# A change to a kernel

A Trainium2 kernel in raw Bass. Each change is traced through the code before it is run; then its result is given, and at the end why.

## The inputs

From the reference program:

~~~python
D_MODEL = 1024
BATCH = 1
SEQ = 512
DEPTH = 1
PLE_DIM = 256
D_FF = 2816
MLA_HEADS = 8
MLA_NOPE = 64
MLA_ROPE = 32
MLA_QK = MLA_NOPE + MLA_ROPE
MLA_V = 64
MLA_Q_RANK = 256
MLA_KV_RANK = 128
ROPE_THETA = 10000.0
DIFF_HEADS = 4
DIFF_QK = 64
DIFF_V = 2 * DIFF_QK
MIX_WIDTH = MLA_HEADS * MLA_V + DIFF_HEADS * DIFF_V
IN_SIZES = (MLA_Q_RANK, MLA_KV_RANK, MLA_ROPE,
            DIFF_HEADS * 2 * DIFF_QK, DIFF_HEADS * 2 * DIFF_QK, DIFF_HEADS * DIFF_V)
N_IN = sum(IN_SIZES)
IN_OFFSETS = [int(v) for v in np.cumsum(IN_SIZES)[:-1]]
Q_BLOCK = 128
EPS = 1e-6
CHUNK = 64
N_META = 16
HEAD_DIM = 64
ROPE_DIM = HEAD_DIM // 4
ROPE_THETA_2 = 500000.0
SB_HEADS = 8
DSA_HEADS = 8
KV_LATENT = 128
NOPE_DIM = HEAD_DIM - ROPE_DIM
IDX_HEADS = 8
IDX_DIM = 64
TOPK_MAX = 256
N_GROUPS = 4
EXP_PER_GROUP = 8
N_EXPERTS = N_GROUPS * EXP_PER_GROUP
TOP_E = 2
D_EXPERT = 512
EXPERT_BLOCK = 128
NORM_EPS = 1e-6
SB_W = SB_HEADS * HEAD_DIM
DSA_W = DSA_HEADS * HEAD_DIM
def setup_inputs(seed=0):
    out = dict(first_inputs(seed))
    for name, value in second_inputs(seed + 1).items():
        if name != "x":
            out[name + "_2"] = value
    return out
def setup_inputs(seed=0):
    import zlib
    import numpy as np
    out = dict(_drawn_inputs(seed))
    spreads = {}
    factors = {'g_ffn1': 2.9,
     'g_q_lat': 8.0,
     'g_kv_lat': 4.904,
     'g_mla_q': 8.0,
     'g_mla_k': 7.337,
     'g_diff_q': 3.609,
     'g_diff_k': 3.032,
     'g_diff_sub': 3.057,
     'g_ffn2': 3.96,
     'g_ple_in': 6.951,
     'b_ple_gate': 6.067,
     'g_ple_out': 3.373,
     'norm_mix_g_2': 3.454,
     'b_group_2': 48.168,
     'b_router_2': 41.064,
     'norm_final_g_2': 8.1,
     'norm_ffn_g_2': 8.0}
    for name, (base, spread) in spreads.items():
        noise = np.random.default_rng([zlib.crc32(name.encode()), seed]).standard_normal(out[name].shape)
        drawn = base * np.exp(spread * noise) if base else spread * noise
        out[name] = __import__('jax').numpy.asarray(drawn.astype(out[name].dtype))
    for name, factor in factors.items():
        out[name] = (out[name] * factor).astype(out[name].dtype)
    return out
~~~

## The kernel

This version passes the check below. Parts that the changes do not touch are left out, as marked.

~~~python
from contextlib import ExitStack
import numpy as np
import concourse.bass as bass
from concourse import mybir
from concourse.bass import ds
F32 = mybir.dt.float32
I32 = mybir.dt.int32
U32 = mybir.dt.uint32
ALU = mybir.AluOpType
ACT = mybir.ActivationFunctionType
AX = mybir.AxisListType.X
P = 128
D = 1024
PLE_STAGE = 9
KD = D // P
S1 = 512
META = 16
S2 = S1 + META
# ... lines 19 to 24 stand in the diff
HEAD_SCALE = 64 ** -0.5
LAMBDA_INIT = 0.2
TOPK = 128
# ... lines 28 to 32 left out
class Geometry:
    def __init__(self, tokens, cuts):
        self.T, self.cuts, self.n = tokens, cuts, tokens // cuts
    def psum(self, PS, bank, lo=0, hi=P):
        if self.cuts == 1:
            return PS[lo:hi, bank, 0:self.n]
        return PS[lo:hi, bank:bank + 2, 0:self.n]
    def row(self, ap):
        if self.cuts == 1:
            return ap
        return ap.rearrange("p (c n) -> p c n", c=2)
    def matmul(self, nc, PS, bank, lhsT, rhs, start, stop, lo=0, m=P):
        for c in range(self.cuts):
            last = nc.tensor.matmul(PS[lo:lo + m, bank + c, 0:self.n], lhsT,
                                    rhs[:, c * self.n:(c + 1) * self.n], start=start, stop=stop)
        return last
G1 = Geometry(S1, 1)
G2 = Geometry(S2, 2)
# ... lines 51 to 53 left out
    def after(self, k=1):
        self.n += k
        return self.n
class Ring:
# ... lines 58 to 68 left out
    def loop_over(self, count, dmas=1):
        for s in range(2):
            self.loads[s] += 16 * dmas * count
# ... lines 72 to 78 stand in the diff
         ("router_bias", 36), ("lambda_q1", 64), ("lambda_k1", 64), ("lambda_q2", 64), ("lambda_k2", 64))
def gain_columns(inputs):
    def columns(a, times=1):
# ... lines 82 to 88 left out
    bias = np.concatenate([np.asarray(inputs["b_group_2"])[0], np.asarray(inputs["b_router_2"])[0]])
    got["router_bias"] = np.tile(bias[None], (P, 1))
    for n, _ in GAINS[-4:]:
        got[n] = np.tile(np.asarray(inputs[n]).reshape(1, 64), (P, 1))
    return np.concatenate([got[n] for n, _ in GAINS], axis=1)
def constants():
# ... lines 95 to 126 left out
    u = np.arange(896) - 384
    c["c_dist"] = np.abs(p[:, None] - u[None, :]).astype(f)
    c["c_slope"] = np.tile(-(2.0 ** (-8.0 * np.arange(1, 5) / 4)).astype(f)[None], (P, 1))
    t = np.arange(640)
# ... lines 131 to 136 stand in the diff
    c["c_g4"] = np.tile((4 - np.arange(4)).astype(f)[None], (P, 1))
    c["c_g8"] = np.tile((8 - np.arange(8)).astype(f)[None], (P, 1))
    e = np.arange(EXPERTS)
    c["c_pair0"] = np.tile((e % BASE).astype(f)[None], (P, 1))
# ... lines 141 to 144 left out
def program(nc, I, out, dbg=None, stop=99):
    ctx = ExitStack()
    with ctx:
        HT0, XN0, WS0, CONST0 = 0, 4224, 8448, 14592
        WORK0, WORDS = 16512, 53200
        M = ctx.enter_context(nc.sbuf_tensor("M", [P, WORDS], F32))
        PS = ctx.enter_context(nc.psum_tensor("PS", [P, 8, 512], F32))
        def at(off, *shape, rows=(0, P), dt=None):
            size = int(np.prod(shape))
            assert off + size <= WORDS, (off, size)
            ap = M[rows[0]:rows[1], off:off + size]
            if dt is not None:
                ap = ap.bitcast(dt)
            if len(shape) == 2:
                return ap.rearrange("p (a b) -> p a b", b=shape[1])
            if len(shape) == 3:
                return ap.rearrange("p (a b c) -> p a b c", b=shape[1], c=shape[2])
            return ap
        hT = at(HT0, KD, S2)
        h1 = hT[:, :, META:S2]
        xnT = at(XN0, KD, S2)
# ... lines 166 to 173 left out
        C = {n: const(w) for n, w in SHAPE_CONSTS}
# ... lines 175 to 177 left out
        ident = C["ident"]
# ... lines 179 to 189 left out
        def stage(eng, name):
            n = stage_no[name] = stage_no.get(name, 0) + 1
            eng.drain().then_inc(stage_done, 1)
            eng.wait_ge(stage_done, WORKERS * n)
# ... lines 194 to 197 left out
        def sems(*names):
            return [sem(n) for n in names]
        small_tiles = sem("small_tiles")
        def before_small(pe, w):
            if w < P:
                pe.sem_inc(small_tiles, 1)
# ... lines 204 to 206 left out
        credits = [(w_used[0], 1), (w_used[1], 1), (tp_free, 2), (ffh_ready, 2), (acc_free, 2)]
# ... lines 208 to 211 left out
        def after(e, s, k=1):
# ... lines 213 to 231 left out
        def norm_dve(dve, G, src, gain, dest=None, signal=True):
# ... lines 233 to 425 left out
        def job_pe(pe, jobs, n, end_chunk=None):
# ... lines 427 to 491 left out
        def v_act(act, dest, n=S1):
# ... lines 493 to 602 left out
            def scores(i, k, j):
                if j == 0:
                    pe.wait_ge(head_in, i * 2 + (k + 1))
                if isinstance(i, int) and i == 0 and k == 0 and j < 2:
                    pass
                else:
                    pe.wait_ge(p_ready, i * 8 + (4 * k + j))
                nc.tensor.matmul(PS[:, j % 2, :], Qs[0:96, k, j * P:(j + 1) * P], KT[0:96, ds(i * 2 + k, 1), :]
                                 if not isinstance(i, int) else KT[0:96, 2 * i + k, :],
                                 start=True, stop=True).then_inc(s_ready, 1)
# ... lines 613 to 680 left out
            def scores(i, k, j):
                if j == 0:
                    pe.wait_ge(d_in, i * 2 + (k + 1))
                if isinstance(i, int) and i == 0 and k == 0 and j < 2:
                    pass
                else:
                    pe.wait_ge(d_b, i * 16 + (2 * (4 * k + j - 1) + 1))
                for m in range(2):
                    rows = slice(64 * m, 64 * m + 64)
                    nc.tensor.matmul(PS[:, 2 * (j % 2) + m, :], Qs[rows, k, j * P:(j + 1) * P], Ks[rows, k, :],
                                     start=True, stop=True).then_inc(d_s, 1)
            def body(i, final):
                for k in range(2):
                    for j in range(4):
                        if j < 3:
                            scores(i, k, j + 1)
                        pe.wait_ge(d_pn, i * 8 + (4 * k + j + 1))
                        pe.wait_ge(d_copied, i * 8 + (4 * k + j + 1))
                        for t in range(4):
                            last = nc.tensor.transpose(PS[:, 4 + j % 2, t * P:(t + 1) * P],
                                                       P1[:, j % 2, t * P:(t + 1) * P], ident)
                        last.then_inc(d_pt, 1)
                        if j == 3 and not (final and k == 1):
                            scores(i if k == 0 else i + 1, 1 - k, 0)
                    pe.wait_ge(d_ofree, i * 2 + (k + 1))
                    pe.wait_ge(d_copied, i * 8 + (4 * k + 6))
                    for t in range(4):
                        last = nc.tensor.matmul(PS[:, 6, :], Vs[:, k, t * P:(t + 1) * P],
                                                PT[:, k, t * S1:(t + 1) * S1], start=t == 0, stop=t == 3)
                    last.then_inc(d_done, 1)
# ... lines 711 to 919 left out
        QB, KB = at(WORK0 + 7840, 4, S2), at(WORK0 + 9952, 4, S2)
        VB = at(WORK0 + 12064, 5, S1)
        QI, KI = at(WORK0 + 14624, 4, S2), at(WORK0 + 16736, S2)
        CKV, KR = at(WORK0 + 17264, S2), at(WORK0 + 17792, S2)
        WI = at(WORK0 + 18320, 5, 8)
        MB = at(WORK0 + 18400, 5, S2)
        YA, YB = at(WORK0 + 21040, 4, S2), at(WORK0 + 23152, 4, S2)
        cidk = at(WORK0 + 25264, S2)
        SCR = WORK0 + 25792
        R1, R2, R3 = at(SCR, 2, S2), at(SCR + 1056, 2, S2), at(SCR + 2112, 2, S2)
        KIW, KRW, CKVW = at(SCR + 3168, KD, P), at(SCR + 4192, KD, P), at(SCR + 5216, KD, P)
        WIW, WUK, WUV = at(SCR + 6240, KD, 8), at(SCR + 6304, 4 * P), at(SCR + 6816, S1)
# ... lines 932 to 936 left out
        c_out, r_x, r_rot, r_out, v2_ready, v2_free = sems("c_out", "r_x", "r_rot", "r_out", "v2_ready", "v2_free")
        ck_ready, ck_out = sems("ck_ready", "ck_out", )
# ... lines 939 to 943 left out
        def proj2_sp(sp):
# ... lines 945 to 965 left out
            for c in range(2):
                s, ready, use = ring.chunk()
# ... lines 968 to 973 stand in the diff
            with pe.Fori(0, 4) as i:
# ... lines 975 to 1007 left out
            for c in range(2):
                s, ready, use = ring.chunk()
                pe.wait_ge(w_ready[s], ready)
                for t, (lo, w) in enumerate(TOK_TILES):
                    k = after("pe", v2_free)
                    pe.wait_ge(v2_free, k)
                    for a in range(KD):
                        last = nc.tensor.matmul(PS[0:w, 2 + (k - 1) % 2, 0:256], xnT[:, a, lo:lo + w],
# ... lines 1016 to 1033 stand in the diff
                pe.wait_ge(b_free, pair + 1)
                G2.matmul(nc, PS, 4 + 2 * (pair % 2), WUK[:, pair * P:(pair + 1) * P], CKV, True, True).then_inc(b_ready, 1)
        def proj2_act(act):
            ring = rings["act"]
            with act.Fori(0, 4) as i:
                for k in range(2):
                    s, ready, use = ring.looped(i, k)
                    act.wait_ge(w_used[s], use + 1)
                    nc.scalar.activation(G2.row((KA if k else QA)[:, ds(i, 1), :].rearrange("p a n -> p (a n)")),
                                         G2.psum(PS, 2 * k), ACT.Copy,
                                         scale=1.0 if k else HEAD_SCALE).then_inc(c_out, 1)
            ring.loop_over(4)
            with act.Fori(0, 4) as i:
                for k in range(2):
                    s, ready, use = ring.looped(i, k)
                    act.wait_ge(w_used[s], use + 1)
                    nc.scalar.activation(G2.row(R1[:, k, :]), G2.psum(PS, 2 * k), ACT.Copy).then_inc(r_x, 1)
            ring.loop_over(4)
            for k in range(2):
                act.wait_ge(ck_ready, k + 1)
                nc.scalar.activation(G2.row(R1[:, k, :]), G2.psum(PS, 2 * k), ACT.Copy).then_inc(r_x, 1)
            act.wait_ge(ck_ready, 3)
# ... lines 1056 to 1063 stand in the diff
                nc.scalar.activation(dest, PS[0:w, 2 + (k - 1) % 2, 0:n], ACT.Copy).then_inc(v2_free, 1)
        def rope2_dve(dve, k, wait, dest):
            dve.wait_ge(r_rot, wait)
            nc.vector.tensor_tensor(G2.row(R2[:, k, :]), G2.psum(PS, 4 + 2 * k), G2.row(sin2), ALU.mult)
            nc.vector.tensor_tensor(R3[:, k, :], R1[:, k, :], cos2, ALU.mult)
            dve.drain()
            nc.vector.tensor_tensor(dest, R2[:, k, :] if len(dest.shape) == 2 else R2[:, k:k + 1, :],
                                    R3[:, k, :] if len(dest.shape) == 2 else R3[:, k:k + 1, :],
                                    ALU.add).then_inc(r_out, 1)
        def proj2_dve(dve):
# ... lines 1074 to 1080 left out
            for k, dest in enumerate((KR, KI)):
                rope2_dve(dve, k, 8 + k + 1, dest)
            ring.chunk(), ring.chunk()
            dve.drain()
            for pair in range(4):
# ... lines 1086 to 1091 stand in the diff
        nones = at(SCR + 7504, P)
        t_in, t_done, t_z, t_ln, t_sp, t_zc, t_a, t_ofree = sems("t_in", "t_done", "t_z", "t_ln", "t_sp",
                                                                      "t_zc", "t_a", "t_ofree")
        credits += [(t_done, 1), (t_ofree, 1)]
        ORDER = (4, 3, 2, 1, 0)
        STEPS = [(k, kt) for k in range(2) for kt in ORDER]
        def spans(kt, lo=None):
# ... lines 1099 to 1108 left out
        def stick_pe(pe):
# ... lines 1110 to 1119 left out
            with pe.Fori(0, 4) as i:
                pe.wait_ge(t_in, i + 1)
                z(i, 0)
                for s, (k, kt) in enumerate(STEPS):
# ... lines 1124 to 1127 left out
                    bank = 2 * (s % 2)
# ... lines 1129 to 1154 left out
        def stick_pool(pool):
            with pool.Fori(0, 4) as i:
                pool.wait_ge(t_done, i * 2 + 1)
                nc.gpsimd.tensor_copy(Qp.rearrange("p (a n) -> p a n", a=1), QA[:, ds(i, 1), :])
                nc.gpsimd.tensor_copy(Kp.rearrange("p (a n) -> p a n", a=1), KA[:, ds(i, 1), :])
                nc.gpsimd.tensor_copy(Vp[:, 0:4, :], VA[:, 0:4, ds(i * P, P)])
                nc.gpsimd.tensor_copy(Vp[0:16, 4:5, :], VA[0:16, 4:5, ds(i * P, P)])
                pool.drain().then_inc(t_in, 1)
# ... lines 1163 to 1192 left out
        def stick_dve(dve):
            nc.vector.memset(nones, -1.0)
            dve.drain()
            with dve.Fori(0, 4) as i:
                for s, (k, kt) in enumerate(STEPS):
# ... lines 1198 to 1214 left out
                    elif kt == 3:
                        nc.vector.tensor_copy(SS[:, 0, lo:S2], SPT[:, s % 2, lo:S2])
                        dve.drain()
                        nc.vector.tensor_tensor(SS[0:16, 0, 512:528], SS[0:16, 0, 512:528], SS[0:16, 1, 512:528], ALU.add)
                    elif kt > 0:
                        new, old = (kt + 1) % 2, kt % 2
                        nc.vector.tensor_copy(SS[:, new, lo:lo + P], SPT[:, s % 2, lo:lo + P])
# ... lines 1222 to 1385 stand in the diff
        credits += [(m_sig, 2), (m_t, 4)]
# ... lines 1387 to 1456 left out
        def out_act(act):
            for n, (t, lo, w, half) in enumerate(HN_JOBS):
                act.wait_ge(hn_ready, n + 1)
                nc.scalar.activation(HN[0:w, t, 512 * half:512 * half + 512], PS[0:w, n % 2, :], ACT.Copy).then_inc(hn_free, 1)
# ... lines 1461 to 1465 left out
        def mix2_pool(pool):
# ... lines 1467 to 1495 stand in the diff
        RG0 = WS0
        XT_, HH, HTT = at(RG0, D), at(RG0 + 2048, S1), at(RG0 + 3072, S1)
        SG2, GROW = at(RG0 + 4096, S1), at(RG0 + 5120, D)
        XG, YO = at(HT0, D), at(HT0 + 2048, D)
# ... lines 1500 to 1532 left out
        rw_in, ss_set, rs5, un_ready, u_stored = sems("rw_in", "ss_set", "rs5", "un_ready", "u_stored")
        ut_ready, ut_out, lg_ready = sems("ut_ready", "ut_out", "lg_ready", )
        ge_in, ge_out, ex_in, ex_out = sems("ge_in", "ge_out", "ex_in", "ex_out")
        e_onehot, e_counted, slots_ready, buf_ready = sems("e_onehot", "e_counted", "slots_ready", "buf_ready")
        w1_in, w3_in, w2_in = ([sem(f"{n}{k}") for k in range(2)] for n in ("w1_in", "w3_in", "w2_in"))
        g_in, y_st = sems("g_in", "y_st")
        x_tp, x_cp, h_one, h_done, h_silu, h_mul, h_tp, h_cp, y_done, y_cp = sems(
            "x_tp", "x_cp", "h_one", "h_done", "h_silu", "h_mul", "h_tp", "h_cp", "y_done", "y_cp")
        comb_in, frs, fout = [sem(f"comb_in{t}") for t in range(5)], sem("frs"), sem("fout")
# ... lines 1542 to 1551 stand in the diff
            pool.drain()
            for c in range(2):
                lo = (BASE + 8 * c) * P
                pool.dma_start(y_dram[lo:lo + 8 * P, :].rearrange("(c p) d -> p c d", p=P),
                               ZERO.unsqueeze(1).to_broadcast([P, 8, D])).then_inc(y_zeroed, 16)
# ... lines 1557 to 1596 left out
                    nc.tensor.matmul(PS[:, 0, 32 * t:32 * t + 32], C["before"] if b == t else ones, ES[:, b, :],
                                     start=b == 0, stop=b == t)
# ... lines 1599 to 1723 left out
        def experts_sp(sp):
# ... lines 1725 to 1745 left out
            with sp.Fori(0, last) as i:
                pair(i + (BASE - 1), [sp.value_load(EBI[0:1, k, ds(i, 1)], min_val=0, max_val=EXPERTS - 1)
# ... lines 1748 to 1754 stand in the diff
                nc.gpsimd.tensor_copy(IDX, BT[:, b:b + 1] if isinstance(b, int) else BT[:, ds(b, 1)])
                pool.drain()
                nc.gpsimd.indirect_dma_start(
                    out=XG, out_offset=None, in_=u_dram,
                    in_offset=bass.IndirectOffsetOnAxis(ap=IDX.bitcast(U32), axis=0)).then_inc(g_in, 16)
# ... lines 1760 to 1764 left out
        def experts_pe(pe):
            def transpose_rows(gathered):
# ... lines 1767 to 1773 stand in the diff
                    last = nc.tensor.matmul(PS[ROWS * k:ROWS * k + ROWS, bank, :],
# ... lines 1775 to 1789 left out
                last.then_inc(h_done, 1)
# ... lines 1791 to 1797 stand in the diff
                for k in range(2):
# ... lines 1799 to 1825 left out
        def experts_dve(dve):
# ... lines 1827 to 1833 left out
            def turned(i):
                dve.wait_ge(h_tp, i + 1)
                nc.vector.tensor_copy(HTT, PS[:, 4, :]).then_inc(h_cp, 1)
# ... lines 1837 to 1981 left out
    I = {n: nc.dram_tensor(n, a.shape, F32, kind="ExternalInput").ap() for n, a in arrays.items()}
# ... lines 1983 to 1999 left out
~~~

## The check

Each version is built for the chip and then run in the instruction-level simulator with its race detector on. The run must end, and the outputs must be finite and agree with the reference within bounds. A version can fail by a data race, a semaphore race, a deadlock, NaN or inf, wrong values, a read of memory that it has not written, or a refusal by the build. The simulator fills memory that was never written with NaN and refuses most reads of bytes that still belong to an earlier tile.

## Change 1, to the kernel above

~~~diff
--- before.py
+++ after.py
@@ -19,6 +19,8 @@
 FF = 2816
 FT = FF // P
 TOK_TILES = [(0, 128), (128, 128), (256, 128), (384, 128), (512, 16)]
+TAIL0 = S2 - 32
+KEYS = (144, 272, 400, S2, S2)
 EPS = 1e-6
 BIG = 1e30
 MLA_SCALE = 96 ** -0.5
@@ -72,7 +74,7 @@
             self.uses[s] += count
 SHAPE_CONSTS = (("ident", P), ("tri", P), ("before", P), ("strict", P), ("negdiag", P), ("bd64", P), ("bd32", P),
                 ("rot32", P), ("rot64", P), ("iota", P), ("slope", 4), ("cidq", 5), ("tokid", 5), ("valid", 5),
-                ("g4", 4), ("g8", 8), ("pair0", 32), ("half0", 32))
+                ("g4", 4), ("g8", 8), ("pair0", 32), ("half0", 32), ("bd16", 8))
 GAINS = (("g_ffn1", 8), ("g_mix", 8), ("g_ffn2", 8), ("g_ple_in", 8), ("b_ple_gate", 8), ("g_ple_out", 8),
          ("norm_mix_g_2", 8), ("g_q_lat", 2), ("g_kv_lat", 1), ("g_diff_sub", 1), ("g_diff_q", 1), ("g_diff_k", 1),
          ("mla_q_nope", 1), ("mla_q_rope", 1), ("mla_k_nope", 1), ("mla_k_rope", 1),
@@ -131,6 +133,8 @@
     cid = np.where(t < META, 0, 1 + (t - META) // 64).astype(f)
     c["c_cidk"] = np.tile(cid[None, :S2], (P, 1))
     c["c_cidq"] = cid.reshape(5, P).T.copy()
+    c["c_cidq"][:, 4] = cid[TAIL0 + p % 32]
+    c["c_bd16"] = (p[:, None] // 16 == np.arange(8)[None, :]).astype(f)
     c["c_tokid"] = (t.reshape(5, P).T - S2).astype(f).copy()
     c["c_valid"] = (t.reshape(5, P).T < S2).astype(f).copy()
     c["c_iota"] = np.tile(np.arange(P, dtype=f)[None], (P, 1))
@@ -968,6 +972,20 @@
                 sp.wait_ge(w_used[s], use)
                 sp.dma_start(slot(s, 0, KD, 256), w2cols(OFF["va"] + 256 * c, 256)).then_inc(w_ready[s], 16)
         SMALL_IN = 16 * 11
+        VBD, CKM = at(SCR + 9300, S1), at(SCR + 9172, P)
+        QTAIL = at(SCR + 8660, 4, P)
+        V_TILES = [(CKV[:, META + P * t:META + P * t + P], P) for t in range(4)]
+        V_TILES += [(CKV[:, 0:META], META), (CKM, P)]
+        V2_JOBS = 10 + 5 + len(V_TILES)
+        tails_set, = sems("tails_set")
+        def proj2_pool(pool):
+            pool.wait_ge(ck_out, 1)
+            nc.gpsimd.tensor_copy(CKM.rearrange("p (h m) -> p h m", h=8), over(CKV[:, 0:META], 8)).then_inc(tails_set, 1)
+            pool.wait_ge(r_out, 12)
+            for i in range(4):
+                nc.gpsimd.tensor_copy(QTAIL[:, i, :].rearrange("p (m r) -> p m r", m=4), over(QI[:, i, TAIL0:S2], 4))
+        def over(ap, a):
+            return ap.unsqueeze(1).to_broadcast([ap.shape[0], a, ap.shape[1]])
         def proj2_pe(pe):
             ring = rings["pe"]
             pe.wait_ge(xn_ready, after("pe", xn_ready, KD))
@@ -1016,18 +1034,20 @@
                                                 slot(s, 0, KD, 256)[:, a, :], start=a == 0, stop=a == KD - 1)
                     last.then_inc(v2_ready, 1)
                 pe.drain().then_inc(w_used[s], 1)
-            for t, (lo, w) in enumerate(TOK_TILES):
+            for t in range(5):
                 k = after("pe", v2_free)
                 pe.wait_ge(v2_free, k)
-                for a in range(KD):
-                    last = nc.tensor.matmul(PS[0:w, 2 + (k - 1) % 2, 0:8], xnT[:, a, lo:lo + w], WIW[:, a, :],
-                                            start=a == 0, stop=a == KD - 1)
+                for m in range(4 if t == 4 else 1):
+                    to, lo, w = (slice(32 * m, 32 * m + 32), TAIL0, 32) if t == 4 else (slice(0, P), t * P, P)
+                    for a in range(KD):
+                        last = nc.tensor.matmul(PS[to, 2 + (k - 1) % 2, 0:8], xnT[:, a, lo:lo + w], WIW[:, a, :],
+                                                start=a == 0, stop=a == KD - 1)
                 last.then_inc(v2_ready, 1)
-            pe.wait_ge(ck_out, 1)
-            for t, (lo, w) in enumerate(TOK_TILES):
+            pe.wait_ge(tails_set, 1)
+            for lhsT, w in V_TILES:
                 k = after("pe", v2_free)
                 pe.wait_ge(v2_free, k)
-                nc.tensor.matmul(PS[0:w, 2 + (k - 1) % 2, :], CKV[:, lo:lo + w], WUV, start=True,
+                nc.tensor.matmul(PS[0:w, 2 + (k - 1) % 2, :], lhsT, WUV, start=True,
                                  stop=True).then_inc(v2_ready, 1)
             pe.wait_ge(r_out, 12)
             for pair in range(4):
@@ -1056,8 +1076,8 @@
             nc.scalar.activation(G2.row(CKV), G2.psum(PS, 0), ACT.Copy).then_inc(ck_out, 1)
             ring.chunk(), ring.chunk()
             jobs = [(w, VA[0:w, t, 256 * c:256 * c + 256], 256) for c in range(2) for t, (lo, w) in enumerate(TOK_TILES)]
-            jobs += [(w, WI[0:w, t, :], 8) for t, (lo, w) in enumerate(TOK_TILES)]
-            jobs += [(w, VB[0:w, t, :], S1) for t, (lo, w) in enumerate(TOK_TILES)]
+            jobs += [(P, WI[:, t, :], 8) for t in range(5)]
+            jobs += [(w, (VB[0:w, t, :] if t < 5 else VBD), S1) for t, (lhsT, w) in enumerate(V_TILES)]
             for w, dest, n in jobs:
                 k = after("act", v2_ready)
                 act.wait_ge(v2_ready, k)
@@ -1086,6 +1106,11 @@
                 dve.wait_ge(b_ready, pair + 1)
                 nc.vector.tensor_tensor(G2.row(KB[:, pair, :]), G2.psum(PS, 4 + 2 * (pair % 2)), G2.row(KR),
                                         ALU.add).then_inc(b_free, 1)
+            dve.wait_ge(v2_free, 2 + V2_JOBS)
+            by_head = VBD.rearrange("p (h d) -> p h d", h=8)
+            nc.vector.tensor_tensor(by_head, by_head, bc(C["bd16"], 64), ALU.mult)
+        def bc(ap, n):
+            return ap.unsqueeze(len(ap.shape)).to_broadcast(list(ap.shape) + [n])
         Qp, Kp, Vp = at(SCR, S2), at(SCR + 528, S2), at(SCR + 1056, 5, P)
         EX, SPT, SS = at(SCR + 1696, 2, S2), at(SCR + 2752, 2, S2), at(SCR + 3808, 2, S2)
         AT = at(SCR + 4864, 5, S2)
@@ -1222,164 +1247,237 @@
                         nc.vector.tensor_tensor(SS[:, new, lo + P:S2], SS[:, old, lo + P:S2], SPT[:, s % 2, lo + P:S2],
                                                 ALU.add)
                     dve.drain()
-        Qj, WIj = at(SCR, 4, P), at(SCR + 512, 16)
-        RL, SC, WK = at(SCR + 528, 2, S2), at(SCR + 1584, S2), at(SCR + 2112, S2)
-        NB, M8 = at(SCR + 2640, S2), at(SCR + 3168, 8)
-        x_in, x_free, x_s, x_r, x_acc = sems("x_in", "x_free", "x_s", "x_r", "x_acc")
-        credits += [(x_free, 1), (x_r, 2), (x_acc, 2)]
-        def index_pool(pool, j, w):
-            pool.wait_ge(x_free, j + 1)
-            if isinstance(j, int):
-                nc.gpsimd.tensor_copy(Qj[:, :, 0:w], QI[:, :, j * P:j * P + w])
-                nc.gpsimd.tensor_copy(WIj[0:w, 0:8], WI[0:w, j, :])
-                nc.gpsimd.tensor_copy(WIj[0:w, 8:9], C["cidq"][0:w, j:j + 1])
-            else:
-                nc.gpsimd.tensor_copy(Qj, QI[:, :, ds(j * P, P)])
-                nc.gpsimd.tensor_copy(WIj[:, 0:8].rearrange("p (a n) -> p a n", a=1), WI[:, ds(j, 1), :])
-                nc.gpsimd.tensor_copy(WIj[:, 8:9], C["cidq"][:, ds(j, 1)])
-            pool.drain().then_inc(x_in, 1)
-        def index_pe(pe, j, w):
-            pe.wait_ge(x_in, j + 1)
-            for h in range(8):
+        RL, SC, WK = at(SCR, 4, S2), at(SCR + 2112, S2), at(SCR + 2640, S2)
+        NB, M8 = at(SCR + 3168, 2, S2), at(SCR + 4224, 8)
+        x_s, x_r, x_acc = sems("x_s", "x_r", "x_acc")
+        X_UNITS = [(j, h) for j in range(5) for h in range(8)]
+        def key_chunks(n):
+            return [(0, n)] if n <= 512 else [(0, n // 2), (n // 2, n // 2)]
+        def by_chunk(ap, n):
+            return ap if n <= 512 else ap.rearrange("p (c n) -> p c n", c=2)
+        def chunk_banks(bank, n):
+            return PS[:, bank, 0:n] if n <= 512 else PS[:, bank:bank + 2, 0:n // 2]
+        def index_pe(pe):
+            for n, (j, h) in enumerate(X_UNITS):
                 rows = slice(64 * (h % 2), 64 * (h % 2) + 64)
-                pe.wait_ge(x_r, j * 8 + (h + 1))
-                before_small(pe, w)
-                for c in range(2):
-                    last = nc.tensor.matmul(PS[0:w, 2 * (h % 2) + c, 0:264], Qj[rows, h // 2, 0:w],
-                                            KI[rows, 264 * c:264 * c + 264], start=True, stop=True)
+                if n >= 4:
+                    pe.wait_ge(x_r, n - 3)
+                q = QI[rows, h // 2, j * P:(j + 1) * P] if j < 4 else QTAIL[rows, h // 2, :]
+                for c, (lo, w) in enumerate(key_chunks(KEYS[j])):
+                    last = nc.tensor.matmul(PS[:, 2 * (n % 4) + c, 0:w], q,
+                                            KI[rows, lo:lo + w], start=True, stop=True)
                 last.then_inc(x_s, 1)
-        def index_act(act, j, w):
-            for h in range(8):
-                act.wait_ge(x_s, j * 8 + (h + 1))
-                act.wait_ge(x_acc, j * 8 + (h + 1))
-                nc.scalar.activation(G2.row(RL[0:w, h % 2, :]), G2.psum(PS, 2 * (h % 2), 0, w), ACT.Relu).then_inc(x_r, 1)
-        def index_dve(dve, j, w):
-            dve.wait_ge(x_in, j + 1)
-            nc.vector.tensor_scalar(NB[0:w], cidk[0:w], WIj[0:w, 8:9], -BIG, ALU.is_gt, ALU.mult)
-            for h in range(8):
-                dve.wait_ge(x_r, j * 8 + (h + 3))
+        def index_act(act):
+            for n, (j, h) in enumerate(X_UNITS):
+                act.wait_ge(x_s, n + 1)
+                if n >= 4:
+                    act.wait_ge(x_acc, n - 3)
+                nc.scalar.activation(by_chunk(RL[:, n % 4, 0:KEYS[j]], KEYS[j]), chunk_banks(2 * (n % 4), KEYS[j]),
+                                     ACT.Relu).then_inc(x_r, 1)
+        def index_dve(dve):
+            for n, (j, h) in enumerate(X_UNITS):
+                keys = KEYS[j]
+                sc, wk, nb = SC[:, 0:keys], WK[:, 0:keys], NB[:, j % 2, 0:keys]
                 if h == 0:
-                    nc.vector.tensor_scalar(SC[0:w], RL[0:w, 0, :], WIj[0:w, 0:1], None, ALU.mult).then_inc(x_acc, 1)
+                    nc.vector.tensor_scalar(nb, cidk[:, 0:keys], C["cidq"][:, j:j + 1], -BIG, ALU.is_gt, ALU.mult)
+                    dve.drain()
+                dve.wait_ge(x_r, n + 1)
+                nc.vector.scalar_tensor_tensor(sc, RL[:, n % 4, 0:keys], WI[:, j, h:h + 1], nb if h == 0 else sc,
+                                               ALU.mult, ALU.add).then_inc(x_acc, 1)
+                dve.drain()
+                if h < 7:
+                    continue
+                for r in range(TOPK // 8):
+                    src = wk if r else sc
+                    nc.vector.max(M8, src)
+                    dve.drain()
+                    nc.vector.match_replace(out=wk, in_to_replace=M8, in_values=src, imm_value=-3e38)
+                    dve.drain()
+                nc.vector.tensor_tensor(wk, wk, sc, ALU.is_equal)
+                dve.drain()
+                nc.vector.scalar_tensor_tensor(MB[:, j, 0:keys], wk, -BIG, nb, ALU.mult, ALU.add)
+        PX = [at(WORK0 + 1056, 8, S2), at(SCR, 8, S2)]
+        PTX, OS, MT = at(SCR + 4224, 3, S1), at(SCR + 5760, 2, S1), at(SCR + 6784, 2, 2 * P)
+        XMIN, XSUM, RSUM = at(SCR + 7296, 40), at(SCR + 7336, 40), at(SCR + 7376, 40)
+        PM = at(SCR + 7416, 2, P)
+        PSF = PS.rearrange("p b n -> p (b n)")
+        E_UNITS = [(j, h) for j in range(4) for h in range(8)] + [(4, 0), (4, 1)]
+        LAST = len(E_UNITS) - 1
+        e_s, e_x, e_p, e_pt, e_copied, e_av, e_os, e_pm = sems("e_s", "e_x", "e_p", "e_pt", "e_copied", "e_av",
+                                                                        "e_os", "e_pm")
+        def main_bank(n):
+            return 1 + n % 3 if n < 24 else 1 + 2 * (n % 2)
+        def bank_before(n):
+            return n - 3 if n < 24 else (22, 23)[n - 24] if n < 26 else n - 2
+        def turn_slots():
+            order = []
+            for n, (j, h) in enumerate(E_UNITS):
+                order.append(("p", n))
+                if h == 1 and j > 0:
+                    order.append(("o", j - 1))
+                if h == 7 or n == LAST:
+                    order.append(("m", j))
+            order.append(("o", 4))
+            return {what: k for k, what in enumerate(order)}
+        SLOT = turn_slots()
+        def slot_bank(k):
+            return 4 + k % 2
+        def unit_keys(n):
+            j = E_UNITS[n][0]
+            return min(j + 1, 4)
+        def unit_scores(n):
+            w = META + P * unit_keys(n)
+            return PSF[:, main_bank(n) * 512 - META:main_bank(n) * 512 - META + w]
+        def unit_rows(n):
+            j, h = E_UNITS[n]
+            return PX[j % 2][:, h, 0:META + P * unit_keys(n)]
+        def dsa_pe(pe):
+            def scores(n):
+                j, h = E_UNITS[n]
+                bank, main = main_bank(n), P * unit_keys(n)
+                if bank_before(n) >= 0:
+                    pe.wait_ge(e_x, bank_before(n) + 1)
+                if j < 4:
+                    rows = slice(64 * (h % 2), 64 * (h % 2) + 64)
+                    q, k = QB[rows, h // 2, j * P:(j + 1) * P], KB[rows, h // 2, :]
+                    nc.tensor.matmul(PS[:, bank - 1, 512 - META:512], q, k[:, 0:META], start=True, stop=True)
+                    nc.tensor.matmul(PS[:, bank, 0:main], q, k[:, META:META + main], start=True,
+                                     stop=True).then_inc(e_s, 1)
+                    return
+                for m in range(4):
+                    rows, to = slice(64 * h, 64 * h + 64), slice(32 * m, 32 * m + 32)
+                    q, k = QB[rows, m, TAIL0:S2], KB[rows, m, :]
+                    nc.tensor.matmul(PS[to, bank - 1, 512 - META:512], q, k[:, 0:META], start=True, stop=True)
+                    last = nc.tensor.matmul(PS[to, bank, 0:main], q, k[:, META:S2], start=True, stop=True)
+                last.then_inc(e_s, 1)
+            def slot_free(k):
+                if k >= 2:
+                    pe.wait_ge(e_copied, k - 1)
+                return slot_bank(k)
+            def turn(n):
+                j, h = E_UNITS[n]
+                bank = slot_free(SLOT["p", n])
+                pe.wait_ge(e_p, n + 1)
+                for t in range(unit_keys(n)):
+                    lo = META + P * t
+                    last = nc.tensor.transpose(PS[:, bank, t * P:(t + 1) * P], PX[j % 2][:, h, lo:lo + P], ident)
+                last.then_inc(e_pt, 1)
+            def turn_meta(j):
+                bank = slot_free(SLOT["m", j])
+                if j < 4:
+                    pe.wait_ge(e_pm, j + 1)
+                    last = nc.tensor.transpose(PS[:, bank, 0:P], PM[:, j % 2, :], ident)
                 else:
-                    nc.vector.scalar_tensor_tensor(SC[0:w], RL[0:w, h % 2, :], WIj[0:w, h:h + 1], SC[0:w], ALU.mult,
-                                                   ALU.add).then_inc(x_acc, 1)
+                    for u in range(2):
+                        last = nc.tensor.transpose(PS[0:META, bank, u * P:(u + 1) * P], PX[0][:, u, 0:META], ident)
+                last.then_inc(e_pt, 1)
+            def turn_out(j):
+                bank = slot_free(SLOT["o", j])
+                pe.wait_ge(e_os, j + 1)
+                for i in range(4 if j < 4 else 1):
+                    last = nc.tensor.transpose(PS[:, bank, i * P:(i + 1) * P], OS[:, j % 2, i * P:(i + 1) * P], ident)
+                last.then_inc(e_pt, 1)
+            def values(n):
+                j, h = E_UNITS[n]
+                out, tiles = 6 + j % 2, unit_keys(n)
+                if h == 0 and j >= 2:
+                    pe.wait_ge(e_os, j - 1)
+                pe.wait_ge(e_copied, SLOT["p", n] + 1)
+                pt = PTX[:, n % 3, :]
+                if j < 4:
+                    for t in range(tiles):
+                        last = nc.tensor.matmul(PS[:, out, h * 64:h * 64 + 64], pt[:, t * P:(t + 1) * P],
+                                                VB[:, t, h * 64:h * 64 + 64], start=t == 0, stop=False,
+                                                skip_group_check=True)
+                    return
+                for t in range(tiles):
+                    for m in range(4):
+                        v = VB[:, t, m * P + h * 64:m * P + h * 64 + 64]
+                        nc.tensor.matmul(PS[32 * m:32 * m + 32, out, h * 64:h * 64 + 64],
+                                         pt[:, t * P + 32 * m:t * P + 32 * m + 32], v, start=t == 0, stop=False,
+                                         skip_group_check=True)
+            def values_meta(j):
+                out = 6 + j % 2
+                pe.wait_ge(e_copied, SLOT["m", j] + 1)
+                if j < 4:
+                    nc.tensor.matmul(PS[:, out, :], MT[:, j % 2, 0:P], VBD, start=False, stop=True,
+                                     skip_group_check=True).then_inc(e_av, 1)
+                    return
+                for u in range(2):
+                    for m in range(4):
+                        v = VB[0:META, 4, m * P + u * 64:m * P + u * 64 + 64]
+                        last = nc.tensor.matmul(PS[32 * m:32 * m + 32, out, u * 64:u * 64 + 64],
+                                                MT[0:META, 0, u * P + 32 * m:u * P + 32 * m + 32], v,
+                                                start=False, stop=True, skip_group_check=True)
+                last.then_inc(e_av, 1)
+            for n in range(3):
+                scores(n)
+            for n, (j, h) in enumerate(E_UNITS):
+                turn(n)
+                if n + 3 <= LAST:
+                    scores(n + 3)
+                if h == 1 and j > 0:
+                    turn_out(j - 1)
+                if h > 0:
+                    values(n - 1)
+                if h == 7 or n == LAST:
+                    turn_meta(j)
+                    values(n)
+                    values_meta(j)
+            turn_out(4)
+        def dsa_pool(pool):
+            for j in range(4):
+                pool.wait_ge(e_p, 8 * j + 8)
+                if j >= 2:
+                    pool.wait_ge(e_pt, SLOT["m", j - 2] + 1)
+                nc.gpsimd.tensor_copy(PM[:, j % 2, :].rearrange("p (h m) -> p h m", h=8),
+                                      PX[j % 2][:, :, 0:META]).then_inc(e_pm, 1)
+        def dsa_act(act):
+            for n in range(LAST + 1):
+                act.wait_ge(e_x, n + 1)
+                nc.scalar.activation(unit_rows(n), unit_rows(n), ACT.Exp, bias=XMIN[:, n:n + 1], scale=-1.0,
+                                     accum_out=XSUM[:, n:n + 1]).then_inc(e_p, 1)
+        def dsa_dve(dve):
+            def masked(n):
+                j = E_UNITS[n][0]
+                dve.wait_ge(e_s, n + 1)
+                nc.vector.tensor_tensor_reduce(unit_rows(n), unit_scores(n), MB[:, j, 0:META + P * unit_keys(n)],
+                                               -HEAD_SCALE, 3e38, ALU.add, ALU.min,
+                                               accum_out=XMIN[:, n:n + 1]).then_inc(e_x, 1)
+            def turned(what, dest, source):
+                dve.wait_ge(e_pt, SLOT[what] + 1)
+                nc.vector.tensor_copy(dest, source).then_inc(e_copied, 1)
+            def out_rows(j):
+                n0, heads = (8 * j, 8) if j < 4 else (32, 2)
+                dve.wait_ge(e_p, n0 + heads)
+                nc.vector.reciprocal(RSUM[:, n0:n0 + heads], XSUM[:, n0:n0 + heads])
                 dve.drain()
-            nc.vector.tensor_tensor(SC[0:w], SC[0:w], NB[0:w], ALU.add)
-            dve.drain()
-            for r in range(TOPK // 8):
-                src = WK if r else SC
-                nc.vector.max(M8[0:w], src[0:w])
-                dve.drain()
-                nc.vector.match_replace(out=WK[0:w], in_to_replace=M8[0:w], in_values=src[0:w], imm_value=-3e38)
-                dve.drain()
-            nc.vector.tensor_tensor(WK[0:w], WK[0:w], SC[0:w], ALU.is_equal)
-            dve.drain()
-            dest = MB[0:w, j, :] if isinstance(j, int) else MB[:, ds(j, 1), :]
-            wk, nb = (WK[0:w], NB[0:w]) if isinstance(j, int) else (
-                WK.rearrange("p (a n) -> p a n", a=1), NB.rearrange("p (a n) -> p a n", a=1))
-            nc.vector.scalar_tensor_tensor(dest, wk, -BIG, nb, ALU.mult, ALU.add)
-            dve.drain().then_inc(x_free, 1)
-        def every_index_tile(eng, tile):
-            with eng.Fori(0, 4) as j:
-                tile(eng, j, P)
-            tile(eng, 4, 16)
-        Qh, Vh = at(SCR, 2, S2), at(SCR + 1056, 2, 320)
-        SX, PX = at(SCR + 1696, 2, S2), at(SCR + 2752, 2, S2)
-        PTX = at(SCR + 3808, 2, 5 * S2)
-        st2 = at(SCR + 9088, 32)
-        e_in, e_done, e_s, e_b, e_nm, e_p, e_pn, e_pt, e_copied, e_ofree = sems(
-            "e_in", "e_done", "e_s", "e_b", "e_nm", "e_p", "e_pn", "e_pt", "e_copied", "e_ofree")
-        credits += [(e_done, 2), (e_copied, 1), (e_ofree, 1), (e_b, 1)]
-        def dsa_steps():
-            return [(k, j, 5 * k + j) + TOK_TILES[j] for k in range(2) for j in range(5)]
-        def dsa_pe(pe):
-            def scores(i, s):
-                k, j, _, lo, w = dsa_steps()[s]
-                if j == 0:
-                    pe.wait_ge(e_in, i * 2 + (k + 1))
-                if not (isinstance(i, int) and s < 2):
-                    pe.wait_ge(e_b, i * 10 + s)
-                before_small(pe, w)
-                for c in range(2):
-                    rhs = Kh[0:64, k, 264 * c:264 * c + 264]
-                    last = nc.tensor.matmul(PS[0:w, 2 * (s % 2) + c, 0:264], Qh[0:64, k, lo:lo + w], rhs,
-                                            start=True, stop=True)
-                last.then_inc(e_s, 1)
-            def body(i, final):
-                for k, j, s, lo, w in dsa_steps():
-                    if j < 4:
-                        scores(i, s + 1)
-                    pe.wait_ge(e_pn, i * 10 + (s + 1))
-                    pe.wait_ge(e_copied, i * 10 + (s + 1))
-                    before_small(pe, w)
-                    for t, (tl, tw) in enumerate(TOK_TILES):
-                        last = nc.tensor.transpose(PS[0:tw, 4 + t // 4, (t % 4) * P:(t % 4) * P + w],
-                                                   PX[0:w, s % 2, tl:tl + tw], ident[0:w, 0:w])
-                    last.then_inc(e_pt, 1)
-                    if j == 4:
-                        if not (final and k == 1):
-                            scores(i if k == 0 else i + 1, 5 * (1 - k))
-                        if k == 0:
-                            pe.wait_ge(e_ofree, i + 1)
-                        pe.wait_ge(e_copied, i * 10 + (s + 2))
-                        for t, (tl, tw) in enumerate(TOK_TILES):
-                            for c in range(2):
-                                last = nc.tensor.matmul(PS[64 * k:64 * k + 64, 6 + c, 0:264],
-                                                        Vh[0:tw, k, t * 64:t * 64 + 64],
-                                                        PTX[0:tw, k, t * S2 + 264 * c:t * S2 + 264 * c + 264],
-                                                        start=t == 0, stop=t == 4)
-                        last.then_inc(e_done, 1)
-            scores(0, 0)
-            with pe.Fori(0, 3) as i:
-                body(i, False)
-            body(3, True)
-        Kh = at(WORK0 + 1056, 2, S2)
-        def dsa_pool(pool):
-            with pool.Fori(0, 4) as i:
-                for k in range(2):
-                    rows = slice(64 * k, 64 * k + 64)
-                    pool.wait_ge(e_done, i * 2 + (k + 1))
-                    nc.gpsimd.tensor_copy(Qh[0:64, k:k + 1, :], QB[rows, ds(i, 1), :])
-                    pool.drain()
-                    nc.gpsimd.tensor_copy(Kh[0:64, k:k + 1, :], KB[rows, ds(i, 1), :])
-                    pool.drain()
-                    v = Vh[:, k, :].rearrange("p (t d) -> p t d", t=5)
-                    nc.gpsimd.tensor_copy(v[:, 0:4, :], VB[:, 0:4, ds(i * 128 + k * 64, 64)])
-                    nc.gpsimd.tensor_copy(v[0:16, 4:5, :], VB[0:16, 4:5, ds(i * 128 + k * 64, 64)])
-                    pool.drain().then_inc(e_in, 1)
-        def dsa_act(act):
-            with act.Fori(0, 4) as i:
-                for k, j, s, lo, w in dsa_steps():
-                    b = s % 2
-                    act.wait_ge(e_nm, i * 10 + (s + 1))
-                    nc.scalar.activation(PX[0:w, b, :], SX[0:w, b, :], ACT.Exp, bias=st2[0:w, b:b + 1],
-                                         accum_out=st2[0:w, 4 + b:5 + b]).then_inc(e_p, 1)
-                    act.wait_ge(e_pt, i * 10 + (s + 1))
-                    pt = PTX[:, k, :].rearrange("p (t q) -> p t q", t=5)
-                    nc.scalar.activation(pt[:, 0:4, lo:lo + w],
-                                         PS[:, 4, :].rearrange("p (t q) -> p t q", t=4)[:, :, 0:w], ACT.Copy)
-                    nc.scalar.activation(pt[0:16, 4, lo:lo + w], PS[0:16, 5, 0:w], ACT.Copy)
-                    act.drain().then_inc(e_copied, 1)
-                act.wait_ge(e_done, i * 2 + 4)
-                nc.scalar.activation(G2.row(YB[:, ds(i, 1), :].rearrange("p a n -> p (a n)")), G2.psum(PS, 6),
-                                     ACT.Copy).then_inc(e_ofree, 1)
-        def dsa_dve(dve):
-            with dve.Fori(0, 4) as i:
-                for k, j, s, lo, w in dsa_steps():
-                    b = s % 2
-                    dve.wait_ge(e_s, i * 10 + (s + 1))
-                    nc.vector.scalar_tensor_tensor(G2.row(SX[0:w, b, :]), G2.psum(PS, 2 * b, 0, w), HEAD_SCALE,
-                                                   G2.row(MB[0:w, j, :]), ALU.mult, ALU.add).then_inc(e_b, 1)
-                    dve.drain()
-                    nc.vector.reduce_max(st2[0:w, 2 + b:3 + b], SX[0:w, b, :], axis=AX)
-                    dve.drain()
-                    nc.vector.tensor_scalar(st2[0:w, b:b + 1], st2[0:w, 2 + b:3 + b], -1.0, None, ALU.mult
-                                            ).then_inc(e_nm, 1)
-                    dve.wait_ge(e_p, i * 10 + (s + 1))
-                    nc.vector.reciprocal(st2[0:w, 6 + b:7 + b], st2[0:w, 4 + b:5 + b])
-                    dve.drain()
-                    nc.vector.tensor_scalar(PX[0:w, b, :], PX[0:w, b, :], st2[0:w, 6 + b:7 + b], None,
-                                            ALU.mult).then_inc(e_pn, 1)
+                dve.wait_ge(e_av, j + 1)
+                nc.vector.tensor_tensor(OS[:, j % 2, 0:heads * 64].rearrange("p (h d) -> p h d", h=heads),
+                                        PS[:, 6 + j % 2, 0:heads * 64].rearrange("p (h d) -> p h d", h=heads),
+                                        bc(RSUM[:, n0:n0 + heads], 64), ALU.mult).then_inc(e_os, 1)
+            masked(0)
+            masked(1)
+            for n, (j, h) in enumerate(E_UNITS):
+                if n + 2 <= LAST:
+                    masked(n + 2)
+                w, bank = P * unit_keys(n), slot_bank(SLOT["p", n])
+                turned(("p", n), PTX[:, n % 3, 0:w], PS[:, bank, 0:w])
+                if h == 0 and j > 0:
+                    out_rows(j - 1)
+                if h == 1 and j > 0:
+                    bank = slot_bank(SLOT["o", j - 1])
+                    turned(("o", j - 1), YB[:, :, (j - 1) * P:j * P], PS[:, bank, :].rearrange("p (i q) -> p i q", i=4))
+                if h == 7:
+                    bank = slot_bank(SLOT["m", j])
+                    turned(("m", j), MT[:, j % 2, 0:P], PS[:, bank, 0:P])
+                if n == LAST:
+                    bank = slot_bank(SLOT["m", 4])
+                    turned(("m", 4), MT[0:META, 0, :], PS[0:META, bank, 0:2 * P])
+            out_rows(4)
+            bank = slot_bank(SLOT["o", 4])
+            turned(("o", 4), YB[:, :, S1:S2],
+                   PS[:, bank, 0:P].rearrange("p (m r) -> p m r", m=4)[:, :, META:2 * META])
         GS = at(SCR, 4, S2)
         GT = at(SCR + 2112, 4, S2)
         m_gate, m_up, m_sig, m_t = sems("m_gate", "m_up", "m_sig", "m_t")
@@ -1467,29 +1565,29 @@
             for t in (KRW, WUK):
                 nc.gpsimd.memset(t, 0.0)
             pool.drain().then_inc(zeroed, 1)
+            proj2_pool(pool); stage(pool, "pool")
+            stick_pool(pool); stage(pool, "pool")
             stage(pool, "pool")
-            stick_pool(pool); stage(pool, "pool")
-            every_index_tile(pool, index_pool); stage(pool, "pool")
             dsa_pool(pool); stage(pool, "pool")
             stage(pool, "pool"); stage(pool, "pool")
         def mix2_pe(pe):
             norm_pe(pe, G2); proj2_pe(pe); stage(pe, "pe")
             stick_pe(pe); stage(pe, "pe")
-            every_index_tile(pe, index_pe); stage(pe, "pe")
+            index_pe(pe); stage(pe, "pe")
             dsa_pe(pe); stage(pe, "pe")
             gates_pe(pe); stage(pe, "pe")
             out_pe(pe); stage(pe, "pe")
         def mix2_act(act):
             norm_act(act, G2, hT); proj2_act(act); stage(act, "act")
             stick_act(act); stage(act, "act")
-            every_index_tile(act, index_act); stage(act, "act")
+            index_act(act); stage(act, "act")
             dsa_act(act); stage(act, "act")
             gates_act(act); stage(act, "act")
             out_act(act); stage(act, "act")
         def mix2_dve(dve):
             norm_dve(dve, G2, hT, g["norm_mix_g_2"]); proj2_dve(dve); stage(dve, "dve")
             stick_dve(dve); stage(dve, "dve")
-            every_index_tile(dve, index_dve); stage(dve, "dve")
+            index_dve(dve); stage(dve, "dve")
             dsa_dve(dve); stage(dve, "dve")
             gates_dve(dve); stage(dve, "dve")
             stage(dve, "dve")
@@ -1542,10 +1640,6 @@
         gfin_in, rows_stored, y_zeroed = sems("gfin_in", "rows_stored", "y_zeroed")
         hsum = sem("hsum")
         credits += [(ut_out, 2)]
-        def bc(ap, n):
-            return ap.unsqueeze(2).to_broadcast([ap.shape[0], ap.shape[1], n])
-        def over(ap, a):
-            return ap.unsqueeze(1).to_broadcast([ap.shape[0], a, ap.shape[1]])
         ZERO = at(WORK0 + 12800, D)
         def zero_rows_pool(pool):
             nc.gpsimd.memset(ZERO, 0.0)
@@ -1748,7 +1842,7 @@
                                       for k in range(2)])
         def expert(name, e, tiles):
             w = I[name][e:e + 1] if isinstance(e, int) else I[name][ds(e, 1)]
-            return w.rearrange("o (a p) n -> p (o a) n", p=P)
+            return w.rearrange("o (p a) n -> p (o a) n", p=P)
         credits += [(x_tp, 1), (h_mul, 1), (y_cp, 1), (y_st, 1)]
         def experts_pool(pool):
             def gather(b):
@@ -1767,7 +1861,7 @@
                 pe.wait_ge(g_in, gathered)
                 for a in range(KD):
                     last = nc.tensor.transpose(PS[:, a // 4, (a % 4) * P:(a % 4) * P + P],
-                                               XG[:, a * P:(a + 1) * P], ident)
+                                               XG.rearrange("t (p c) -> t c p", c=KD)[:, a, :], ident)
                 last.then_inc(x_tp, 1)
             def both(bank, wide, weights, a, start, stop):
                 for k in range(2):
@@ -1791,7 +1885,8 @@
             def w2(i):
                 pe.wait_ge(h_mul, i + 2)
                 for a in range(4):
-                    last = nc.tensor.transpose(PS[:, 4, a * P:(a + 1) * P], HH[:, a * P:(a + 1) * P], ident)
+                    last = nc.tensor.transpose(PS[:, 4, a * P:(a + 1) * P],
+                                               HH.rearrange("t (p c) -> t c p", c=4)[:, a, :], ident)
                 last.then_inc(h_tp, 1)
                 pe.wait_ge(h_cp, i + 1)
                 pe.wait_ge(y_cp, i + 1)
~~~

### Trace

1. Inventory of the diff, in order.
- Constants: `TAIL0 = 496`, `KEYS`, an 8-column `bd16`, and `c_cidq` column 4 rebuilt for 32-row tails.
- proj2: VBD at SCR+9300, CKM at SCR+9172, QTAIL at SCR+8660, semaphore `tails_set`, a Pool routine, a WI tail written four times over 32-row quadrants, and six V tiles.
- proj2_act/dve: job lists and a `bd16` multiply on VBD.
- Index stage: static 40 units, four bank pairs, RL ring of 4, semaphores x_s, x_r, x_acc.
- DSA stage: 34 units. Scores use banks 0–3, turns 4–5, outputs 6–7. New buffers are PX, PTX, OS, MT, PM, XMIN, XSUM, RSUM; semaphores are e_*.
- mix2: stage calls replaced. `bc` and `over` move up.
- Experts: weight rows, XG and HH are permuted.

2. Space. SCR = 16512+25792 = 42304, so 10896 words remain. VBD ends at SCR+9812. CKM ends at 9300 and QTAIL at 9172. In DSA, PX[1] ends at 4224, PTX at 5760, OS at 6784, MT at 7296, RSUM at 7416, PM at 7672. None overlap QTAIL or VBD. PX[0] covers WORK0+1056 to 5280, where the old Kh also began, below QB at 7840. The shape constants grow from 1375 to 1383 words. With the gains' 358 that is 1741 of 1920; the remaining users of that region are in left-out lines.

3. Does proj2 read CKM before it exists? Pool waits `ck_out` 1 and then increments `tails_set`; PE waits `tails_set` 1 before the V tiles. The jobs number 10+5+6 = 21 = V2_JOBS. DVE waits `2 + V2_JOBS` before masking VBD; the 2 matches two initial credits if v2_free starts with them, but that setup is left out. CKM column 16h+m holds meta token m, so VBD row 16h+m keeps only head h after the multiply. This is consistent with PM's `(h m)` order.

4. WI tail: each m writes `PS[32m:32m+32, bank, 0:8]`, with a inner and `start=a == 0`. Bits are cleared only in that quadrant, so the four groups do not disturb one another. QTAIL repeats tokens 496..527 four times, and `cid[TAIL0 + p % 32]` agrees with it.

5. Key limits. Query 127 has cid 2, which reaches key 143, so KEYS[0] = 144 suffices. Query 255 has cid 4 (271), query 383 cid 6 (399), query 511 cid 8 (527). At least 144 keys exist for 16 rounds of 8. The old code also masked with -BIG before the top-k, so the selection agrees.

6. Index semaphores. Unit 4 on PE waits x_r 1, so ACT has emptied banks 0–1. ACT unit 4 waits x_acc 1, so RL slot 0 has been read. Unit 20 needs 17 of each; unit 39 needs 36. NB alternates by j, and drains separate the SC and WK steps. Nothing blocks.

7. DSA turns. Slot k waits `e_copied` k-1. The PE order is p(n), then o at h=1, then m at h=7, the same as `turn_slots`. At the end both PE and DVE run p33, o3, m4, o4. `turn_out(0)` in unit 9 waits e_os 1, which DVE gives in unit 8 after e_av 1 from PE's unit 7. `scores(26)` waits e_x 25, and DVE reaches masked(24) in its trip 22. No cycle appears.

8. Is PX[0] overwritten too early? masked(16) waits e_s 17. scores(16) follows turn_meta(0), which waited e_pm 1, and follows turns 0..13. The transposes and the Pool read are therefore finished.

9. Score banks. Unit 0 fills bank 1 columns 0:128; unit 1 puts its meta scores in bank 1 columns 496:512. The columns are disjoint, and bank 1 holds 384 main columns at most while j < 3. From n=24 on, mains use banks 1 and 3 and metas 0 and 2; `bank_before(24)` = 22 releases bank 1's last columns. No bytes overlap. However, DVE may read bank 1 for unit 0 after e_s 1 while PE writes unit 1's meta there. No wait keeps them apart, and units 0 and 1 use different row tiles. The Trainium skill's PSUM page calls same-bank, same-quadrant access by two engines a collision even at disjoint columns. This stays a possible conflict, dependent on timing.

10. Values, j=0, bank 6, all 128 partitions. Is each head's partial sum still accumulable when meta arrives? Head 0 runs `start=t == 0, stop=False` on columns 0:64: bits are cleared over the bank, then set on 0:64. Head 1 again has start true on columns 64:128. By the Trainium skill's PSUM page, a starting matmul clears the written bits of the whole 2 KiB bank in the quadrants it writes, leaving data. Head 0's bits are now clear. By head 7 only columns 448:512 have set bits.

11. Then `values_meta(0)` runs `nc.tensor.matmul(PS[:, out, :], MT[:, j % 2, 0:P], VBD, start=False, stop=True, skip_group_check=True)` over 512 columns. Where a bit is clear it overwrites. Columns 0:448 keep only the meta part P·V; the sums over ordinary keys for heads 0..6 vanish. Only head 7 is complete.

12. Could an intermediate trip hide this? For j=3, each head has four tiles. Tiles 1..3 accumulate properly because they follow their own start. The next head's start clears the bits afterwards, so the same loss occurs at meta. For j=4, each quadrant m writes u=0 and later u=1 with a start, so u=0's bits are clear when its 16-row meta matmul comes; head u=0 of every pair is lost there too. Nothing sets the bits again between, and `skip_group_check=True` is passed on these matmuls, so the fault would not be stopped as a group error.

13. Size of the error. OS divides by XSUM, which counts all keys, so seven of eight heads are finite but lack nearly the whole attention output for tokens past meta. YB feeds the gates and the output. All values remain finite.

14. Experts. Weight row p*8+c pairs with XG column p*8+c; for w2, row p*4+c pairs with HH column p*4+c. Contractions agree. `bc` on a two-dimensional operand gives the old result.

15. Weighing. The cleared written bits of steps 10–12 occur on every schedule. The bank sharing of step 9 comes earlier in the stage but touches disjoint columns and depends on timing. The forecast is finite wrong values from the second block's sparse attention, with a bank conflict as the main alternative.

Verdict before the run: it gives wrong values (chance of passing: 10 in 100).

### Result

The version failed with a data race.

~~~text
PsumBankConflict: PSUM bank conflict (core 0): PE WRITE(PS) and the earlier PE WRITE(PS) both use PSUM bank 1, partitions 0-31, and nothing orders them: the earlier instruction is PE instruction #2589 and engine PE is only synchronized with PE instructions through #2587. PSUM collision: two Tensor Engine matmuls from different row tiles (stationary operands at SBUF partitions 0 and 64, tiling mode 64x128) write the same PSUM bank quadrant (partitions 0-127 and 0-127) without ordering. The PE array runs different row tiles of one tiling mode concurrently; on trn2 this is NRT error 1004 (PSUM_COLLISION) at 4 or more fp32 columns per matmul and silently wrong sums at 1-2 columns.
Prior Instruction I-2104 :  PE Matmult out=[dt.float32@PS_set+512:[[4096, 128], [1, 128]]] in=[dt.float32@M_set+26480:[[53200, 64], [1, 128]], dt.float32@M_set+24352:[[53200, 64], [1, 128]]] start_tensor_calc=True stop_tensor_calc=True tile_size=(64, 128) tile_position=(0, 0)  update:S[e_s]++1
Current Instruction I-2105 :  PE Matmult out=[dt.float32@PS_set+1008:[[4096, 128], [1, 16]]] in=[dt.float32@M_set+3431264:[[53200, 64], [1, 16]], dt.float32@M_set+3429152:[[53200, 64], [1, 128]]] start_tensor_calc=True stop_tensor_calc=True tile_size=(64, 128) tile_position=(64, 0) 
~~~

## Trying a fix

Step 9 saw this bank shared, but feared a DVE read; the message sets PE against PE. I-2104 is unit 0's main product: `PS_set+512`, 128 columns, row tile 0. I-2105 is unit 1's meta product: `PS_set+1008`, 16 columns, row tile 64. Both lie in bank 1, since `main_bank(0)` is 1 and unit 1 writes `PS[:, bank - 1, 512 - META:512]` beside bank 2. `bank_before` gives neither unit a wait. The added three-bank ring sets this off, and every neighbouring pair with the later unit outside bank 1 repeats it below unit 24. A repair must keep each unit in flight in banks of its own; 16 + 384 columns fit one bank, so one matmul suffices. Steps 10 to 12's loss also needs a cure: one clearing start per output bank and quadrant.

~~~diff
--- before.py
+++ after.py
@@ -1328,5 +1328,6 @@
         def unit_scores(n):
             w = META + P * unit_keys(n)
-            return PSF[:, main_bank(n) * 512 - META:main_bank(n) * 512 - META + w]
+            lo = main_bank(n) * 512 - (META if n >= 24 else 0)
+            return PSF[:, lo:lo + w]
         def unit_rows(n):
             j, h = E_UNITS[n]
@@ -1341,4 +1342,8 @@
                     rows = slice(64 * (h % 2), 64 * (h % 2) + 64)
                     q, k = QB[rows, h // 2, j * P:(j + 1) * P], KB[rows, h // 2, :]
+                    if n < 24:
+                        nc.tensor.matmul(PS[:, bank, 0:META + main], q, k[:, 0:META + main], start=True,
+                                         stop=True).then_inc(e_s, 1)
+                        return
                     nc.tensor.matmul(PS[:, bank - 1, 512 - META:512], q, k[:, 0:META], start=True, stop=True)
                     nc.tensor.matmul(PS[:, bank, 0:main], q, k[:, META:META + main], start=True,
@@ -1388,5 +1393,5 @@
                     for t in range(tiles):
                         last = nc.tensor.matmul(PS[:, out, h * 64:h * 64 + 64], pt[:, t * P:(t + 1) * P],
-                                                VB[:, t, h * 64:h * 64 + 64], start=t == 0, stop=False,
+                                                VB[:, t, h * 64:h * 64 + 64], start=h == 0 and t == 0, stop=False,
                                                 skip_group_check=True)
                     return
@@ -1395,5 +1400,5 @@
                         v = VB[:, t, m * P + h * 64:m * P + h * 64 + 64]
                         nc.tensor.matmul(PS[32 * m:32 * m + 32, out, h * 64:h * 64 + 64],
-                                         pt[:, t * P + 32 * m:t * P + 32 * m + 32], v, start=t == 0, stop=False,
+                                         pt[:, t * P + 32 * m:t * P + 32 * m + 32], v, start=h == 0 and t == 0, stop=False,
                                          skip_group_check=True)
             def values_meta(j):
~~~

Units 0 to 23 each own one of banks 1 to 3, at most 400 columns, and reuse follows `e_x` of unit n-3. From 24 on, the pairs 0-1 and 2-3 stay disjoint; the waits for 22 and 23 still cover their old users. Later heads find their bits clear, overwrite, then accumulate with the meta term. Counts and space are unchanged. The remaining risk is a hidden fault later in the sparse attention or the permuted experts; a pass is more likely. Chance of passing: 77 in 100.

The patched version passed the check.

The pass confirms the set of four hunks, though none was run alone and the patched version was not run on a chip. It cures the fault: pending units no longer share a bank. "A repair must keep each unit in flight in banks of its own" is too strong; a wait between the row tiles would also order them. "every neighbouring pair with the later unit outside bank 1 repeats it" is shown only as a shared bank: the run reports units 0 and 1 alone, and from unit 3 on, transposes over all 128 partitions stand between the scores of neighbouring units. The three-unit ring stays, leaving bank 0 idle below unit 24. `bank_before(24)` could be 21, bank 1's last user.

## Why change 1 failed

The deciding rule is in the message and in the Trainium skill's PSUM page: different row tiles of one tiling mode may not write one bank quadrant unordered, disjoint columns included. Before the change, `Qh[0:64, ...]` and `Kh[0:64, ...]` kept every score matmul in one row tile, and successive steps alternated bank pairs. A chip would be harmed too: both writes exceed 4 columns, where the page and the message give error 1004. No chip run is shown.

The trace in hindsight. Step 9 went wrong in its rule. It noted that unit 1's meta lands in bank 1 and that "units 0 and 1 use different row tiles", yet cited only the rule for two engines and called the conflict "possible", "dependent on timing". It never applied the rule for two TensorE writes. `if bank_before(n) >= 0:` shows that no wait separates them, and the check reports missing order. The DVE read against PE write that it did name is likewise unordered in the failing version (not run to a report); the patched version's separate banks remove it.

Steps 10 to 12 found a second fault by the PSUM page. The first run stopped before showing it, and no run tested its cure, `start=h == 0 and t == 0`, alone. Step 13's "seven of eight heads" holds for blocks 0 to 3 only; in the tail block, step 12's loss takes four of eight. Step 15 ranked this later fault above the earlier bank conflict, which made the forecast wrong.

To carry over. When matmuls whose operands start at different SBUF partitions (0 and 64 here) are issued with nothing ordering them, list the PSUM bank of every write, small side pieces included, and require a wait, an explicit drain, separate banks or one row tile wherever two row tiles of one tiling mode share a bank quadrant, even at disjoint columns.
